# A change to a kernel

A Trainium2 kernel in raw Bass. Each change is traced through the code before it is run; then its result is given, and at the end why.

## The inputs

From the reference program:

~~~python
D_MODEL = 1024
BATCH = 1
SEQ = 256
DEPTH = 2
N_MEM = 256
D_FF = 2816
EPS = 1e-6
GLA_HEADS = 4
GLA_DK = D_MODEL // 2 // GLA_HEADS
GLA_DV = D_MODEL // GLA_HEADS
GLA_GATE_RANK = 16
GLA_GATE_TAU = 16.0
GLA_CHUNK = 64
MLA_HEADS = 8
MLA_Q_RANK = 384
MLA_KV_RANK = 256
MLA_NOPE = 128
MLA_ROPE = 64
MLA_DV = 128
ROPE_BASE = 10000.0
Q_BLOCK = 128
MEM_HEADS = 4
MEM_DH = 128
MEM_Q_WIDTH = MEM_HEADS * MEM_DH
MIX_WIDTH = D_MODEL + MEM_Q_WIDTH
GLA_WIDTHS = (GLA_HEADS * GLA_DK, GLA_HEADS * GLA_DK, GLA_HEADS * GLA_DV,
              GLA_GATE_RANK, GLA_HEADS * GLA_DV, MEM_Q_WIDTH)
GLA_IN = sum(GLA_WIDTHS)
GLA_SPLITS = tuple(int(c) for c in np.cumsum(GLA_WIDTHS)[:-1])
MLA_WIDTHS = (MLA_Q_RANK, MLA_KV_RANK, MLA_ROPE, MEM_Q_WIDTH)
MLA_IN = sum(MLA_WIDTHS)
MLA_SPLITS = tuple(int(c) for c in np.cumsum(MLA_WIDTHS)[:-1])
N_GLA = (DEPTH + 1) // 2
N_MLA = DEPTH // 2
RET_HEADS = 4
RET_QK_DIM = 128
RET_V_DIM = 256
MLSTM_HEADS = 4
MLSTM_QK_DIM = 128
def setup_inputs(seed=0):
    out = dict(first_inputs(seed))
    for name, value in second_inputs(seed + 1).items():
        if name != "x":
            out[name + "_2"] = value
    return out
def setup_inputs(seed=0):
    import zlib
    import numpy as np
    out = dict(_drawn_inputs(seed))
    spreads = {}
    factors = {'ffn1_norm': 3.849,
     'ffn2_norm': 5.106,
     'mix_norm': 2.693,
     'mem_norm': 8.0,
     'memq_norm': 8.0,
     'memk_norm': 8.0,
     'gla_b_alpha': 2.801,
     'gla_out_norm': 5.767,
     'mla_q_norm': 8.0,
     'mla_kv_norm': 8.0,
     'mla_qn_norm': 8.0,
     'mla_qr_norm': 8.0,
     'mla_kn_norm': 8.0,
     'mla_kr_norm': 8.0,
     'b_merge_2': 8.0,
     'conv_b_2': 8.0,
     'ret_norm_g_2': 26.29,
     'mlstm_norm_g_2': 190.991}
    for name, (base, spread) in spreads.items():
        noise = np.random.default_rng([zlib.crc32(name.encode()), seed]).standard_normal(out[name].shape)
        drawn = base * np.exp(spread * noise) if base else spread * noise
        out[name] = __import__('jax').numpy.asarray(drawn.astype(out[name].dtype))
    for name, factor in factors.items():
        out[name] = (out[name] * factor).astype(out[name].dtype)
    return out
~~~

## The kernel

This version passes the check below. Parts that the changes do not touch are left out, as marked.

~~~python
from contextlib import ExitStack
import numpy as np
import concourse.bass as bass
from concourse import mybir
F32 = mybir.dt.float32
F32R = mybir.dt.float32r
BF16 = mybir.dt.bfloat16
U32 = mybir.dt.uint32
ACT = mybir.ActivationFunctionType
ALU = mybir.AluOpType
AX_X = mybir.AxisListType.X
P = 128
T = 256
D = 1024
DT = D // P
FF = 2816
FPAIRS = FF // 256
SLOT = 2048
# ... lines 19 to 25 stand in the diff
GLA_C = 64
GLA_TAU = 16.0
LAYERS = 2
DEEP_ALPHA = (2 * LAYERS) ** 0.25
NEG = -3.0e38
FFN_SLOTS = 3 * FPAIRS
GLA_IN_SLOTS = 1 + 10 + 4
MEM_SLOTS = 2 + 2
MLA_IN_SLOTS = 5
MLA_UP_SLOTS = 3 + 1 + 1
WOUT_SLOTS = 6
PROJ_SLOTS = 4
IN2_SLOTS = 4 + 1 + 4 * 7
PAIRS2 = IN2_SLOTS - 1
_n = [0]
# ... lines 41 to 51 left out
FFN_END = {3: B2, 4: B2 + LAYER2_SLOTS, 5: B2 + 2 * LAYER2_SLOTS}
assert SLOTS % RING == 0 and LAYER2_SLOTS % RING == 0 and B2 % RING == 0
PARAMS = {}
# ... lines 55 to 59 left out
NPARAM = sum(w for _, w in PARAMS.values())
# ... lines 61 to 80 left out
def build(nc, d_slots, d_x, d_mem, d_params, d_params2, d_consts, d_lngb, d_out):
    with ExitStack() as ctx:
# ... lines 83 to 87 left out
        whi = sb("whi", [P, RING, SLOT], F32R)
        wlo = sb("wlo", [P, RING, SLOT], F32R)
# ... lines 90 to 94 left out
        params = sb("params", [P, NPARAM])
# ... lines 96 to 104 left out
        ps = ctx.enter_context(nc.psum_tensor("ps", [P, 8, 512], F32))
# ... lines 106 to 108 left out
        def par(name, i=0):
            o, _ = PARAMS[name]
            return params[:, o + i:o + i + 1]
# ... lines 112 to 138 left out
        loaded = sem("loaded")
        raw_full = [sem(f"raw_full{j}") for j in range(RING)]
        hi_ready, lo_ready, slot_used = sem("hi_ready"), sem("lo_ready"), sem("slot_used")
# ... lines 142 to 144 left out
        ffn_mul, ffn_hh, ffn_hl = sem("ffn_mul"), sem("ffn_hh"), sem("ffn_hl")
        fin_hi, fin_lo, fin_step, fin_sq = sem("fin_hi"), sem("fin_lo"), sem("fin_step"), sem("fin_sq")
        first_sq, first_add = sem("first_sq"), sem("first_add")
        piece_full = [[sem(f"piece{c}_{i}") for i in range(PIECES - 1)] + [raw_full[c]] for c in range(3)]
        x_full = [sem(f"x_full{i}") for i in range(PIECES)]
# ... lines 150 to 172 left out
        down_half, out_half = sem("down_half"), sem("out_half")
        ln_sum, ln_stats, ln_mean, ln_rstd, ln_centred = (
            sem("ln_sum"), sem("ln_stats"), sem("ln_mean"), sem("ln_rstd"), sem("ln_centred"))
# ... lines 176 to 184 left out
        def act_hi(act, c, r=0):
# ... lines 186 to 189 left out
            act.activation(whi[:, j], raw[:, j], ACT.Copy).then_inc(hi_ready, 1)
        def dve_lo(dve, c, r=0):
            j = c % RING
            dve.wait_ge(hi_ready, c + 1 + 3 * r)
            dve.tensor_tensor(wlo[:, j], raw[:, j], whi[:, j].bitcast(F32), ALU.subtract).then_inc(lo_ready, 1)
        PIECE = SLOT // PIECES
        def act_piece_hi(act, c, i):
            act.wait_ge(piece_full[c][i], 16)
            w = slice(i * PIECE, (i + 1) * PIECE)
            act.activation(whi[:, c, w], raw[:, c, w], ACT.Copy).then_inc(hi_ready if i == PIECES - 1 else piece_hi, 1)
        def dve_piece_lo(dve, c, i):
            if i == PIECES - 1:
                dve.wait_ge(hi_ready, c + 1)
            else:
                dve.wait_ge(piece_hi, (PIECES - 1) * c + i + 1)
            w = slice(i * PIECE, (i + 1) * PIECE)
            dve.tensor_tensor(wlo[:, c, w], raw[:, c, w], whi[:, c, w].bitcast(F32), ALU.subtract)\
                .then_inc(lo_ready if i == PIECES - 1 else piece_lo, 1)
        def pe_piece(pe, c, k):
            i, part = divmod(k, DT // PIECES)
            if part == 0:
                if i == PIECES - 1:
                    pe.wait_ge(lo_ready, c + 1)
                else:
                    pe.wait_ge(piece_lo, (PIECES - 1) * c + i + 1)
        def pe_weight(pe, out, j, o, hi, lo, start, stop, n=P):
            pe.matmul(out, whi[:, j, o:o + n], hi, start=start, stop=False, skip_group_check=True)
            pe.matmul(out, whi[:, j, o:o + n], lo, start=False, stop=False, skip_group_check=True)
            return pe.matmul(out, wlo[:, j, o:o + n], hi, start=False, stop=stop, skip_group_check=True)
# ... lines 219 to 231 left out
        def pe_pairs_first(pe, outs, js, ready_hi, ready_lo):
            blocks = [(out[:, m * T:(m + 1) * T], j, m * P) for out, j in zip(outs, js) for m in range(2)]
            for k in range(DT):
                ready_hi(k)
                for b, (out, j, o) in enumerate(blocks):
                    w = slice(k * 256 + o, k * 256 + o + P)
                    pe.matmul(out, whi[:, j, w], in_hi[:, k], start=(k == 0 and b % 2 == 0), stop=False,
                              skip_group_check=True)
                    pe.matmul(out, wlo[:, j, w], in_hi[:, k], start=False, stop=False, skip_group_check=True)
                ready_lo(k)
                for b, (out, j, o) in enumerate(blocks):
                    w = slice(k * 256 + o, k * 256 + o + P)
                    last = pe.matmul(out, whi[:, j, w], in_lo[:, k], start=False, stop=False, skip_group_check=True)
                    if k == DT - 1 and b % 2:
                        last.then_inc(slot_used, 1)
        def pe_pair_tok(pe, out, j, at=range(DT)):
            for t in range(2):
                o = out[:, t * 256:(t + 1) * 256]
                for k in range(DT):
                    w_hi, w_lo = whi[:, j, k * 256:(k + 1) * 256], wlo[:, j, k * 256:(k + 1) * 256]
# ... lines 252 to 256 left out
        def pe_acc_last(pe, j, hi, lo):
            for b in range(4):
                for m in (2 * b, 2 * b + 1):
                    for kk in range(2):
                        last = pe_weight(pe, acc[:, m], j, kk * D + m * P, hi(kk), lo(kk), False, False)
                last.then_inc(acc_bank if b < 3 else slot_used, 1)
        def pe_acc_slot(pe, j, hi, lo, first=False):
            for kk in range(2):
                for m in range(DT):
                    last = pe_weight(pe, acc[:, m], j, kk * D + m * P, hi(kk), lo(kk),
                                     first and kk == 0 and m % 2 == 0, False)
            return last
        def act_split(act, src, hi):
            act.activation(hi, src, ACT.Copy).then_inc(split_hi, 1)
        def dve_split(dve, n, src, hi, lo):
            dve.wait_ge(split_hi, n + 1)
            dve.tensor_tensor(lo, src, hi.bitcast(F32), ALU.subtract).then_inc(split_lo, 1)
# ... lines 274 to 283 left out
        def pe_rms(pe, n, plan, mat=None, squares=None):
            if squares is None:
# ... lines 286 to 288 left out
            for out, tiles in plan:
                for i, t in enumerate(tiles):
                    last = pe.matmul(out, ones if mat is None else mat, t, start=(i == 0), stop=(i == len(tiles) - 1),
                                     skip_group_check=True)
            last.then_inc(rms_pe, 1)
        SQUARE_STEPS = 7
        def pool_squares(pool, n, ready, src, sq, step, done):
            first = n * (SQUARE_STEPS - 1)
            for i in range(4):
# ... lines 298 to 301 left out
                if i:
                    pool.wait_ge(step, first + 2 * i)
                    pool.tensor_tensor(sq[:, 0:2], sq[:, 0:2], v, ALU.add).then_inc(done if i == 3 else step, 1)
# ... lines 305 to 311 left out
        h_hi = sb("h_hi", [P, 2, T], F32R)
        h_lo = sb("h_lo", [P, 2, T], F32R)
        LASTF = FPAIRS - 1
        last_hi, last_lo = in_hi[:, 8:10], in_lo[:, 8:10]
# ... lines 316 to 322 left out
        def pe_ffn(pe, f, c, r3, parts=None, between=None):
# ... lines 324 to 333 left out
            def down(i, s, i3, hi, lo, first=False):
                pe.wait_ge(lo_ready, c + s + 1 + 3 * r3 + 3 * i3)
                pe.wait_ge(ffn_hl, fb + i + 1)
                pe_acc_slot(pe, (c + s) % RING, lambda kk: hi[:, kk], lambda kk: lo[:, kk], first).then_inc(slot_used, 1)
            if is_first(f):
                def ready(k):
                    pe_piece(pe, 0, k)
                    pe.wait_ge(fin_lo, k + 1)
                pe_pair_first(pe, gate0_ps, 0, range(DT), ready).then_inc(slot_used, 1)
                pe_pair_first(pe, up0_ps, 1, range(DT), lambda k: pe_piece(pe, 1, k)).then_inc(slot_used, 1)
            else:
                hi_part, lo_part = parts or (lambda k: pe.wait_ge(fin_hi, DT * f + k + 1),
                                             lambda k: pe.wait_ge(fin_lo, DT * f + k + 1))
                pe.wait_ge(lo_ready, c + 2 + 3 * r3)
                pe_pairs_first(pe, (gate0_ps, up0_ps), (c % RING, (c + 1) % RING), hi_part, lo_part)
            if parts is None:
                pe.wait_ge(fin_sq, f + 1)
                for k in range(2):
                    last = pe.matmul(ffn_sums, ones, sq_ffn[:, k], start=(k == 0), stop=(k == 1), skip_group_check=True)
# ... lines 353 to 358 left out
            down(0, 4, 0, h_hi, h_lo, True)
            peel = PEEL if is_first(f) else 0
            for i in range(1, 1 + peel):
# ... lines 362 to 365 left out
                down(i, 4, i, h_hi, h_lo)
            with pe.Fori(1 + peel, LASTF) as i:
                gate(i + 1, 2, i, gate_ps)
                up(i + 1, 3, i, up_ps)
                down(i, 4, i, h_hi, h_lo)
            pe.wait_ge(lo_ready, c + FFN_SLOTS + 3 * r3)
            pe.wait_ge(ffn_hl, fb + FPAIRS)
            pe_acc_last(pe, (c + FFN_SLOTS - 1) % RING, lambda kk: last_hi[:, kk], lambda kk: last_lo[:, kk])
        x_tok = x[:, :, :].rearrange("p a b -> p (a b)").rearrange("p (t h n) -> p t h n", t=2, h=2)
# ... lines 375 to 388 left out
        def pe_turn_y(pe, m, t):
            for h in range(2):
                pe.wait_ge(y_done, 4 * m + 2 * t + h + 1)
                for k in range(4):
                    last = pe.transpose(turn_bank(m, t, h)[:, k * P:(k + 1) * P], x_tok[:, t, h, k * P:(k + 1) * P], ident)
# ... lines 394 to 399 left out
        def dve_tok_lo(dve, m, t):
            for h in range(2):
                k, a = slice(4 * h, 4 * h + 4), slice(t * P, (t + 1) * P)
# ... lines 403 to 405 left out
        def pe_tok_half(pe, out, w_hi, w_lo, t, m=None, pause=None, then=None):
            a, o = slice(t * P, (t + 1) * P), out[:, t * 256:(t + 1) * 256]
            for g in range(2):
                if m is not None:
                    pe.wait_ge(tok_hi, 4 * m + 2 * t + g + 1)
                for k in range(4 * g, 4 * g + 4):
                    if k == pause:
                        then()
                    w = slice(k * 256, k * 256 + 256)
                    pe.matmul(o, in_hi[:, k, a], w_hi[:, w], start=(k == 0), stop=False, skip_group_check=True)
                    pe.matmul(o, in_hi[:, k, a], w_lo[:, w], start=False, stop=False, skip_group_check=True)
                if m is not None:
                    pe.wait_ge(tok_lo, 4 * m + 2 * t + g + 1)
                for k in range(4 * g, 4 * g + 4):
                    w = slice(k * 256, k * 256 + 256)
                    last = pe.matmul(o, in_lo[:, k, a], w_hi[:, w], start=False, stop=(k == DT - 1), skip_group_check=True)
            return last
        def pe_first_pair(pe, outs, m):
            w = [(first_hi(u), first_lo(u)) for u in range(2)]
            pe_tok_half(pe, outs[0], *w[0], 0, m)
            pe_tok_half(pe, outs[1], *w[1], 0, None, 6, lambda: pe_turn_y(pe, m, 1))
            pe_tok_half(pe, outs[0], *w[0], 1, m).then_inc(slot_used, 1)
            pe_tok_half(pe, outs[1], *w[1], 1).then_inc(slot_used, 1)
        def pe_down_part(pe, j, hi, lo, t, h, first=False):
            o, a = ps[:, 2 * t + h, :], slice(t * P, (t + 1) * P)
            for kk in range(2):
                w = slice(kk * D + h * 512, kk * D + h * 512 + 512)
                pe.matmul(o, hi[:, kk, a], whi[:, j, w], start=(first and kk == 0), stop=False, skip_group_check=True)
# ... lines 434 to 439 stand in the diff
            def gate(i, s, i3):
                pe.wait_ge(lo_ready, c + s + 1 + 3 * i3)
                pe.wait_ge(ffn_silu, fb + i)
                pe_pair(pe, gate_ps, (c + s) % RING).then_inc(slot_used, 1)
            def up(i, s, i3):
                pe.wait_ge(lo_ready, c + s + 1 + 3 * i3)
                pe.wait_ge(ffn_mul, fb + i)
                pe_pair(pe, up_ps, (c + s) % RING).then_inc(slot_used, 1)
            def down(i, s, i3, first=False):
                pe.wait_ge(lo_ready, c + s + 1 + 3 * i3)
                pe.wait_ge(ffn_hl, fb + i + 1)
                for t in range(2):
                    for h in range(2):
                        last = pe_down_part(pe, (c + s) % RING, h_hi, h_lo, t, h, first)
                last.then_inc(slot_used, 1)
            pe.wait_ge(lo_ready, c + 2)
            if m_in is None:
                pe_pairs_first(pe, (gate0_ps, up0_ps), (c % RING, (c + 1) % RING),
                               lambda k: pe.wait_ge(fin_hi, DT * f + k + 1), lambda k: pe.wait_ge(fin_lo, DT * f + k + 1))
                pe.wait_ge(fin_sq, f + 1)
                for k in range(2):
                    last = pe.matmul(ffn_sums, ones, sq_ffn[:, k], start=(k == 0), stop=(k == 1), skip_group_check=True)
# ... lines 462 to 470 left out
            else:
# ... lines 472 to 474 left out
                for kk in range(2):
                    for t in range(2):
                        last = pe.transpose(ps[:, 3, kk * T + t * P:kk * T + (t + 1) * P],
                                            hidden[:, t * 256 + kk * P:t * 256 + (kk + 1) * P], ident)
                last.then_inc(h_turned, 1)
                up(0, 3, 0)
            down(0, 4, 0, True)
            with pe.Fori(1, LASTF - 1) as i:
                gate(i + 1, 2, i)
                up(i + 1, 3, i)
                down(i, 4, i)
            gate(LASTF, 2, LASTF - 1)
            up(LASTF, 3, LASTF - 1)
            s9, s10 = c + FFN_SLOTS - 2, c + FFN_SLOTS - 1
            pe.wait_ge(lo_ready, s9 + 1)
            pe.wait_ge(ffn_hl, fb + LASTF)
            for h in range(2):
                pe_down_part(pe, s9 % RING, h_hi, h_lo, 0, h)
            pe.wait_ge(lo_ready, s10 + 1)
# ... lines 494 to 499 stand in the diff
            pe_down_part(pe, s10 % RING, last_hi, last_lo, 1, 0).then_inc(down_half, 1)
            if m_out is not None:
                pe_turn_y(pe, m_out, 0)
            pe_down_part(pe, s10 % RING, last_hi, last_lo, 1, 1).then_inc(slot_used, 1)
        def wait_down(dve, f, t, h):
            if t == 1 and h == 1:
                dve.wait_ge(slot_used, FFN_END[f])
            else:
                dve.wait_ge(down_half, 3 * (f - 3) + 2 * t + h + 1)
        def act_ffn_in_tile(act, gain, k):
            act.activation(in_hi[:, k], x[:, k], ACT.Copy, scale=par(gain, k)).then_inc(fin_hi, 1)
        def act_ffn_in(act, gain, tiles):
            for k in range(DT):
                tiles(act, k)
                act_ffn_in_tile(act, gain, k)
        def dve_ffn_in(dve, f, gain, k):
            dve.wait_ge(fin_hi, DT * f + k + 1)
            dve.scalar_tensor_tensor(in_lo[:, k], x[:, k], par(gain, k), in_hi[:, k].bitcast(F32), ALU.mult, ALU.subtract)\
                .then_inc(fin_lo, 1)
        def pool_ffn_in(pool, f, tiles):
            pool_squares(pool, f - 1, lambda k: tiles(pool, k), x, sq_ffn, fin_step, fin_sq)
# ... lines 521 to 523 left out
        def dve_first_sum(dve):
            dve.wait_ge(first_sq, 1)
            for i in range(1, 4):
# ... lines 527 to 529 left out
                dve.tensor_tensor(sq_ffn[:, 0:2], sq_ffn[:, 0:2], sq_ffn[:, 2 * i:2 * i + 2], ALU.add)\
                    .then_inc(first_add if i < 3 else fin_sq, 1)
        def act_ffn(act, f, c, r3, normed, after_first=None, then=None):
# ... lines 533 to 541 left out
            def hidden_hi(i, used, hi):
                act.wait_ge(ffn_mul, fb + i + 1)
                if used is not None:
                    act.wait_ge(slot_used, used + c + 3 * r3)
                act.activation(flat(hi), hidden, ACT.Copy).then_inc(ffn_hh, 1)
            if is_first(f):
                act_first_squares(act)
                for i in range(PIECES):
# ... lines 550 to 553 left out
            if normed:
                act_log_exp(act)
                act.wait_ge(fin_sums, f + 1)
                act.activation(stat[:, :], ffn_banks(f)[1], ACT.Ln, scale=1.0 / D, bias=eps[:, 0:1]).then_inc(fin_log, 1)
# ... lines 558 to 561 left out
            if normed:
                hidden_hi(0, None, h_hi)
            else:
                act.wait_ge(h_turned, f - 3)
                act.activation(flat(h_hi), ps[:, 3, :], ACT.Copy).then_inc(ffn_hh, 1)
            peel = PEEL if is_first(f) else 0
            def round(i):
# ... lines 569 to 571 left out
                hidden_hi(i, 2 + 3 * i, h_hi)
# ... lines 573 to 575 left out
            if after_first is not None:
# ... lines 577 to 581 left out
            if f in (3, 4):
                act_first_hi(act, FFN_END[f], 0)
            hidden_hi(LASTF, None, last_hi)
            if then is not None:
                then(act)
            if f in (3, 4):
                act_first_hi(act, FFN_END[f] + 1, 1)
# ... lines 589 to 591 left out
        def dve_ffn(dve, f, c, r3, normed, before_last=None, then=None):
# ... lines 593 to 600 left out
            def mul(i, up_slots, src=up_ps):
# ... lines 602 to 606 left out
                dve.wait_ge(ffn_hl, fb + i)
                dve.tensor_tensor(hidden, silu_t, src, ALU.mult).then_inc(ffn_mul, 1)
            def hidden_lo(i, hi, lo):
                dve.wait_ge(ffn_hh, fb + i + 1)
                src = ps[:, 3, :] if isinstance(i, int) and i == 0 and not normed else hidden
                dve.tensor_tensor(flat(lo), src, flat(hi).bitcast(F32), ALU.subtract).then_inc(ffn_hl, 1)
            if is_first(f):
                dve_first_sum(dve)
                for i in range(PIECES):
# ... lines 616 to 624 left out
            hidden_lo(0, h_hi, h_lo)
            with dve.Fori(1, LASTF) as i:
# ... lines 627 to 630 left out
                hidden_lo(i, h_hi, h_lo)
                dve_lo(dve, c + 4, r3 + i)
            if before_last is not None:
# ... lines 634 to 637 left out
            hidden_lo(LASTF, last_hi, last_lo)
            if then is not None:
                then(dve)
            if f in (3, 4):
                dve_first_lo(dve, FFN_END[f], 0)
# ... lines 643 to 645 left out
        def dve_add(dve, i, slots, scale, then=None):
            for k in range(DT):
# ... lines 648 to 651 left out
                dve.scalar_tensor_tensor(x[:, k], acc[:, k], scale, x[:, k], ALU.mult, ALU.add).then_inc(x_done, 1)
                if then is not None and k:
                    then(k - 1)
            if then is not None:
# ... lines 656 to 671 left out
        def pe_scores(pe, n, b, products):
            for h in range(ATT_HEADS[n]):
                for t in range(2):
                    pairs = products(h, t)
                    for i, (q, k) in enumerate(pairs):
                        last = pe.matmul(att_tile(n, att_ps(n, b), t)[:, h], q, k[:, 0:att_keys(n, t)], start=(i == 0),
                                         stop=(i == len(pairs) - 1), skip_group_check=True)
# ... lines 679 to 688 left out
        def pe_attend(pe, n, b, probs_t, value):
            out, src = banks(b, ATT_HEADS[n] // 2, ATT_HEADS[n], T), att_view(n, probs_t)
            pe.wait_ge(att_act[n], AA("copied"))
            for h in range(ATT_HEADS[n]):
                pe.matmul(out[:, h], value(h, 0), src[:, h, 0:T], start=True, stop=False, skip_group_check=True)
                o = out[:, h, P:T] if n in ATT_MLA else out[:, h]
                last = pe.matmul(o, value(h, 1), src[:, h, T:], start=False, stop=True, skip_group_check=True)
            last.then_inc(att_pe[n], 1)
        def dve_att_max(dve, n, b, probs):
# ... lines 698 to 700 left out
            if n in ATT_MLA:
                dve.tensor_tensor(att_view(n, probs), src, bcast(const("causal"), ATT_HEADS[n]), ALU.add).then_inc(att_masked, 1)
# ... lines 703 to 734 left out
        def dve_att_parts(dve, n, sp, b, k0, at, m):
            dve_split(dve, sp, banks(b, ATT_HEADS[n] // 2, ATT_HEADS[n], T)[:, k0:k0 + m], in_hi[:, at:at + m], in_lo[:, at:at + m])
        def pe_out_part(pe, c, i, at, kk, ms):
            j = (c + i) % RING
            if kk == 0:
                pe.wait_ge(lo_ready, c + i + 1)
            a_hi, a_lo = in_hi[:, at[2 * i + kk]], in_lo[:, at[2 * i + kk]]
            for m in ms:
                last = pe_weight(pe, acc[:, m], j, kk * D + m * P, a_hi, a_lo, i == 0 and kk == 0 and m % 2 == 0, False)
            return last
        def pe_out_last(pe, c, at):
            i = WOUT_SLOTS - 1
            pe.wait_ge(lo_ready, c + i + 1)
            pe_acc_last(pe, (c + i) % RING, lambda kk: in_hi[:, at[2 * i + kk]], lambda kk: in_lo[:, at[2 * i + kk]])
        def pe_out(pe, c, i, at):
            pe.wait_ge(lo_ready, c + i + 1)
            pe_acc_slot(pe, (c + i) % RING, lambda kk: in_hi[:, at[2 * i + kk]], lambda kk: in_lo[:, at[2 * i + kk]])\
# ... lines 752 to 771 left out
        def pe_mem_sums(pe):
            pe.wait_ge(mem_sq_done, 1)
            pe.wait_ge(fin_log, 1)
            for k in range(2):
                last = pe.matmul(mem_sums, ones, mem_sq[:, k], start=(k == 0), stop=(k == 1), skip_group_check=True)
            last.then_inc(mem_sums_done, 1)
        def act_mem_factor(act):
            act_log_exp(act)
            act.wait_ge(mem_sums_done, 1)
            act.activation(stat_mem[:, :], mem_sums, ACT.Ln, scale=1.0 / D, bias=eps[:, 0:1]).then_inc(mem_log, 1)
# ... lines 782 to 805 left out
        def act_mem(act, c, n, e):
# ... lines 807 to 820 left out
            act_rms_factor(act, RMS_MIX[n], sums_main, stat[:, :], D)
# ... lines 822 to 834 left out
        def pool_mix_squares(pool, n):
            pool.wait_ge(mix_sq, 4 * n + 1)
            for i in range(1, 4):
# ... lines 838 to 840 left out
                pool.tensor_tensor(sq_main[:, 0:2], sq_main[:, 0:2], sq_main[:, 2 * i:2 * i + 2], ALU.add)\
# ... lines 842 to 897 left out
        def pe_gla(pe):
# ... lines 899 to 915 left out
            for h in range(HEADS):
                last = pe.matmul(z_ps[:, h], w_alpha[:, h * P:(h + 1) * P], g_low,
                                 start=True, stop=True, skip_group_check=True)
# ... lines 919 to 926 left out
            for h in range(HEADS):
                q0 = h * T
                for t in (1, 0):
                    pe.matmul(ps[:, h, (1 - t) * P:(2 - t) * P], g_ke[:, q0 + t * P:q0 + (t + 1) * P],
                              g_qe[:, q0 + t * P:q0 + (t + 1) * P], start=True, stop=True, skip_group_check=True)
                qi = lambda n: g_qi[:, q0 + n * GLA_C:q0 + (n + 1) * GLA_C]
                pe.matmul(ps[:, h, 256:320], g_k1[:, q0:q0 + P], qi(1), start=True, stop=True, skip_group_check=True)
                pe.matmul(ps[:, h, 320:384], g_k2[:, h], qi(2), start=True, stop=True, skip_group_check=True)
                pe.matmul(ps[:, h, 384:448], g_k3[:, h], qi(3), start=True, stop=True, skip_group_check=True)
                last = pe.matmul(ps[:, h, 448:512], g_k1[:, q0 + P:q0 + 2 * P], qi(3), start=True, stop=True,
                                 skip_group_check=True)
# ... lines 938 to 941 left out
            for h in range(HEADS):
                v = lambda t: g_v[:, t, h * 256:(h + 1) * 256]
                pe.matmul(gla_out(0, h), g_sc[:, h, P:2 * P], v(0), start=True, stop=True, skip_group_check=True)
                pe.matmul(gla_out(1, h), g_sc[:, h, 2 * P:384], v(0), start=True, stop=False, skip_group_check=True)
                last = pe.matmul(gla_out(1, h), g_sc[:, h, 0:P], v(1), start=False, stop=True, skip_group_check=True)
# ... lines 947 to 956 left out
            def out(i, ms):
                for kk in range(2):
                    last = pe_out_part(pe, L0_OUT, i, GLA_OUT_AT, kk, ms)
# ... lines 960 to 1059 left out
        def dve_gla(dve):
# ... lines 1061 to 1067 left out
            for h in range(HEADS):
                last = dve.tensor_scalar(g_z[:, h * T:(h + 1) * T], z_ps[:, h], par("b_alpha", h), None, ALU.add)
# ... lines 1070 to 1074 left out
            dve.tensor_tensor_scan(g_b, const("chunk_scan"), g_z, 0.0, ALU.mult, ALU.add).then_inc(gla_dve, 1)
# ... lines 1076 to 1127 left out
            for t in range(2):
                for h in range(HEADS):
                    last = dve.bn_stats(g_parts[:, 4 * t + h], gla_out(t, h))
# ... lines 1131 to 1138 left out
            dve.tensor_tensor(g_ms[:, :], g_ms[:, :], g_mv[:, :, 1], ALU.add).then_inc(gla_ms, 1)
            lo(13)
            def gated(h):
                dve.wait_ge(evicted, E_IN[0] + S_R + h)
                w = slice(h * 256, (h + 1) * 256)
# ... lines 1144 to 1212 left out
        def pe_mla(pe):
# ... lines 1214 to 1226 left out
            def latent_sums(out, group):
                k0, n, _, dim = group
                for k in range(n):
                    last = pe.matmul(out, ones_half if dim == 64 else ones, m_lat_sq[:, k0 + k], start=(k == 0),
                                     stop=(k == n - 1), skip_group_check=True)
                return last
            c = L1_UP
            def chunk(i):
# ... lines 1235 to 1240 left out
                if i in TOK:
                    places = KV_AT if i < 2 else CQ_AT
                    for t in range(2):
                        o, a = out[:, t * 512:(t + 1) * 512], slice(t * P, (t + 1) * P)
                        for k, at in enumerate(places):
                            first = k * 1024 + 512 * i if i < 2 else k * 512
                            w = slice(first, first + 512)
                            pe.matmul(o, in_hi[:, at, a], whi[:, j, w], start=(k == 0), stop=False)
                            pe.matmul(o, in_hi[:, at, a], wlo[:, j, w], start=False, stop=False)
                            last = pe.matmul(o, in_lo[:, at, a], whi[:, j, w], start=False, stop=(k == len(places) - 1))
# ... lines 1251 to 1255 left out
                else:
                    a = slice((i - 5) * P, (i - 4) * P)
                    for half in range(2):
                        o = out[:, half * 512:half * 512 + 512]
                        for k, at in enumerate(KV_AT):
                            w = slice(k * 1024 + half * 512, k * 1024 + half * 512 + 512)
                            pe.matmul(o, in_hi[:, at, a], whi[:, j, w], start=(k == 0), stop=False)
                            pe.matmul(o, in_hi[:, at, a], wlo[:, j, w], start=False, stop=False)
                            last = pe.matmul(o, in_lo[:, at, a], whi[:, j, w], start=False, stop=(k == 1))
# ... lines 1265 to 1295 left out
            def out(i, kk, ms=range(DT)):
                if kk == 0:
                    pe.wait_ge(split_lo, SPLIT_MEMO[1] + i + 1)
                return pe_out_part(pe, L1_OUT, i, MLA_OUT_AT, kk, ms)
# ... lines 1300 to 1464 left out
        def dve_mla(dve):
# ... lines 1466 to 1472 left out
            def reduce(i):
                dve.wait_ge(mla_sq, i + 1)
                dve.tensor_reduce(tok_ms[:, TOK.index(i)], m_sq[i % 2].rearrange("p (g f) -> p g f", f=P), AX_X, ALU.add)\
# ... lines 1476 to 1517 left out
            for i in range(2):
                r = slice(64 * i, 64 * i + 64)
                last = dve.tensor_tensor(m_kr2[r, i], m_kr[r], m_kr_t[r], ALU.add)
# ... lines 1521 to 1541 left out
            dve.tensor_tensor(m_qr, m_qr, m_qr_t, ALU.add).then_inc(mla_dve, 1)
# ... lines 1543 to 1566 left out
        def pe_scores2(pe, q, k):
            for h in range(HEADS):
                pe.matmul(ps[:, h, 0:P], k[:, h, P:T], q[:, h, P:T], start=True, stop=True, skip_group_check=True)
                last = pe.matmul(ps[:, h, P:384], k[:, h, 0:P], q[:, h, :], start=True, stop=True, skip_group_check=True)
# ... lines 1571 to 1573 left out
        def pe_values2(pe, v, sums=None):
            def both(t, h, w, first, done, tk):
                last = pe.matmul(head_out(t, h), w, v[:, tk, h * 256:(h + 1) * 256], start=first, stop=done,
                                 skip_group_check=True)
                if sums is not None:
                    last = pe.matmul(sums(t, h), w, ones[:, 0:1], start=first, stop=done, skip_group_check=True)
# ... lines 1580 to 1588 left out
        def dve_head_stats(dve, n, rd=None):
            for t in range(2):
                for h in range(HEADS):
                    last = dve.bn_stats(hn_parts[:, 4 * t + h], head_out(t, h))
# ... lines 1593 to 1598 left out
            if rd is None:
# ... lines 1600 to 1609 left out
        def dve_head_shift(dve, n, rd=None):
            dve.wait_ge(hn_r, n + 1)
            if rd is None:
# ... lines 1613 to 1640 left out
        def dve_head_lo(dve, n, sp, gain, k0, m, at):
            dve.wait_ge(split_hi, sp + 1)
# ... lines 1643 to 1646 left out
        LN_SUMS = 12
        ln_parts6 = sb("ln_parts6", [P, 2, 24])
# ... lines 1649 to 1653 left out
        def dve_ln_add(dve, l, i, v, new, t, part):
            dve.scalar_tensor_tensor(v, v, DEEP_ALPHA, new, ALU.mult, ALU.add).then_inc(ln_sum, 1)
            dve.wait_ge(ln_sum, LN_SUMS * l + i)
            dve.bn_stats(ln_parts6[:, t, 6 * part:6 * part + 6], v).then_inc(ln_stats, 1)
# ... lines 1658 to 1663 left out
        def dve_ln_tok(dve, l, which, t, stats, parts):
            q = 4 * l + 2 * which + t
            dve.wait_ge(ln_stats, LN_SUMS * l + stats)
            dve.bn_aggr(ln_mv[:, t], ln_parts6[:, t, 0:6 * parts]).then_inc(ln_mean, 1)
            dve.wait_ge(ln_mean, q + 1)
            dve.wait_ge(gb_loaded[which], 16 * (l + 1))
            g, b = gains[which][:, 0], gains[which][:, 1]
            for h in range(2):
                v = x_tok[:, t, h]
                dve.scalar_tensor_tensor(v, v, ln_mv[:, t, 0:1], g[:, h], ALU.subtract, ALU.mult).then_inc(ln_centred, 1)
            dve.wait_ge(ln_rstd, q + 1)
            for h in range(2):
                v = x_tok[:, t, h]
                dve.wait_ge(ln_centred, 2 * q + h + 1)
                dve.scalar_tensor_tensor(v, v, ln_r[:, t:t + 1], b[:, h], ALU.mult, ALU.add).then_inc(y_done, 1)
# ... lines 1679 to 1697 left out
        def dve_entry(dve, t, h):
            wait_down(dve, 3, t, h)
            dve.wait_ge(x_tok_set, 1)
            v = x_tok[:, t, h]
            dve.scalar_tensor_tensor(v, ps[:, 2 * t + h, :], 0.5, v, ALU.mult, ALU.add).then_inc(y_done, 1)
        def dve_ln2_add(dve, l, t, h):
            wait_down(dve, l + 4, t, h)
            dve_ln_add(dve, l, 9 + 2 * t + h, x_tok[:, t, h], ps[:, 2 * t + h, :], t, h)
        def layer2_pe(pe, l):
            r3 = l * (LAYER2_SLOTS // RING)
            er = l * PAIRS2
            sp = SPLIT_B2 + l * SPLITS2
# ... lines 1710 to 1733 left out
            for i, row in enumerate((ROW_A, ROW_E)):
                for t in range(2):
                    o = 256 + 8 * i + 4 * t
                    last = pe.matmul(ps[:, 7, o:o + 4], rows[0:4, row, t * P:(t + 1) * P], ident[0:4, 0:4],
                                     start=True, stop=True, skip_group_check=True)
# ... lines 1739 to 1765 left out
            def parts(at):
                def ready(k):
                    if k in at:
                        pe.wait_ge(split_lo, sp + at[k])
# ... lines 1770 to 1781 left out
            for k in range(DT):
                ready(k)
                w = slice(k * 256, k * 256 + 256)
                for t in range(2):
                    o, a = ps[:, 0, t * 256:(t + 1) * 256], slice(t * P, (t + 1) * P)
                    pe.matmul(o, in_hi[:, k, a], whi[:, c % RING, w], start=(k == 0 and t == 0), stop=False,
                              skip_group_check=True)
                    pe.matmul(o, in_hi[:, k, a], wlo[:, c % RING, w], start=False, stop=False, skip_group_check=True)
                    last = pe.matmul(o, in_lo[:, k, a], whi[:, c % RING, w], start=False, stop=False, skip_group_check=True)
            last.then_inc(slot_used, 1)
            def out_tile(i, t, pause=None, then=None):
                pe.wait_ge(lo_ready, c + i + 1)
                j = (c + i) % RING
                return pe_tok_half(pe, ps[:, out_bank(i, t), :], whi[:, j], wlo[:, j], t, None, pause, then)
# ... lines 1796 to 1799 left out
            pe.wait_ge(ln_sum, LN_SUMS * l + 4)
# ... lines 1801 to 1803 left out
        def layer2_act(act, l):
# ... lines 1805 to 1812 left out
            def hi(s):
                act_hi(act, B2 + s + 2, r3)
            def copy(s, out, func=ACT.Copy):
                hi(s)
# ... lines 1817 to 1819 left out
            def copy_turned(s):
                hi(s)
                used(s)
                p = slice(2 * (s - S_RQK), 2 * (s - S_RQK) + 2)
# ... lines 1824 to 1826 left out
            def merge_gate(s, out, i):
                used(s)
                for m in range(2):
                    last = act.activation(out[:, 2 * i + m], pair(bank2(s))[:, m], ACT.Sigmoid,
                                          bias=par2(l, "b_merge", (8 if out is gate_b else 0) + 2 * i + m))
# ... lines 1832 to 1840 left out
            hi(0)
# ... lines 1842 to 1849 left out
            hi(S_GATES)
# ... lines 1851 to 1887 left out
            hi(S_GA)
# ... lines 1889 to 1891 left out
            hi(S_GA + 1)
            act_head_norm(act, n + 1, l_o)
            merge_gate(S_GA + 1, gate_a, 1)
            for i in range(2, 4):
                hi(S_GA + i)
                merge_gate(S_GA + i, gate_a, i)
            for i in range(3):
                hi(S_GB + i)
                merge_gate(S_GB + i, gate_b, i)
            act_head_hi(act, n, ret_gain, 0, 4, 8)
            hi(S_GB + 3)
# ... lines 1903 to 1941 left out
        def layer2_dve(dve, l):
# ... lines 1943 to 1945 left out
            sp = SPLIT_B2 + l * SPLITS2
            def lo(s):
                dve_lo(dve, B2 + s + 2, r3)
            def turn(p):
# ... lines 1950 to 1954 left out
                dve.tensor_tensor(v, v, w, ALU.add).then_inc(ret_dve, 1)
            def conv(g):
                dve.wait_ge(evicted, E_B2 + pair2(S_MQK) + g + 1 + er)
                for d in range(4):
                    if d:
                        dve.wait_ge(ml_dve, LD(f"conv{g}_{d - 1}", l))
                    for m in (2 * g, 2 * g + 1):
# ... lines 1962 to 1964 left out
                        else:
                            last = dve.scalar_tensor_tensor(l_c[:, m, d:T], l_qk[:, m, 0:T - d], w, l_c[:, m, d:T],
                                                            ALU.mult, ALU.add)
# ... lines 1968 to 1976 left out
            else:
                dve_ln2_add(dve, l - 1, 1, 0)
                dve_tok_lo(dve, 2 * l, 0)
                dve_ln2_add(dve, l - 1, 1, 1)
                dve_ln_tok(dve, l - 1, 1, 1, 12, 2)
# ... lines 1982 to 1992 left out
            dve.tensor_tensor_scan(rows[0:4, ROW_B], ones_row, rows[0:4, ROW_F], 0.0,
                                   ALU.mult, ALU.add).then_inc(ml_dve, 1)
# ... lines 1995 to 2062 left out
            dve_head_lo(dve, n, sp, ret_gain, 0, 4, 8)
            lo(32)
            dve_head_lo(dve, n, sp + 1, ret_gain, 4, 2, 0)
            dve_head_lo(dve, n, sp + 2, ret_gain, 6, 2, 2)
# ... lines 2067 to 2071 left out
            def mix(i):
# ... lines 2073 to 2077 left out
                dve.tensor_tensor(v, v, w, ALU.add).then_inc(mix_dve, 1)
            def mix_lo(i):
                k = slice(2 * i, 2 * i + 2)
                dve_split(dve, sp + 6 + i, gate_a[:, k], in_hi[:, k], in_lo[:, k])
            OUT_ORDER = ((0, 0), (0, 1), (1, 0), (1, 1), (2, 0), (3, 0), (2, 1), (3, 1))
            def out(i, t):
# ... lines 2084 to 2087 left out
                v = x_tok[:, t, i // 2, (i % 2) * 256:(i % 2 + 1) * 256]
                dve_ln_add(dve, l, OUT_ORDER.index((i, t)) + 1, v, ps[:, out_bank(i, t), t * 256:(t + 1) * 256], t, i)
            dve_lo(dve, B2_RET + 2, r3)
            dve_head_lo(dve, n + 1, sp + 3, ml_gain, 0, 4, 4)
# ... lines 2092 to 2097 left out
            dve_head_lo(dve, n + 1, sp + 4, ml_gain, 4, 2, 8)
            dve_head_lo(dve, n + 1, sp + 5, ml_gain, 6, 2, 10)
# ... lines 2100 to 2117 left out
            out(1, 0)
            out(1, 1)
            dve_first_lo(dve, B2_FFN + 1 + 3 * r3, 1)
            out(2, 0)
            out(3, 0)
            dve_ln_tok(dve, l, 0, 0, 6, 4)
            out(2, 1)
            dve_tok_lo(dve, 2 * l + 1, 0)
            out(3, 1)
            dve_ln_tok(dve, l, 0, 1, 8, 4)
            dve_tok_lo(dve, 2 * l + 1, 1)
            dve_ffn(dve, l + 4, B2_FFN, r3, False)
            for h in range(2):
                dve_ln2_add(dve, l, 0, h)
            dve_ln_tok(dve, l, 1, 0, 10, 2)
# ... lines 2133 to 2141 stand in the diff
            pool.dma_start(m_dram[l], rows[0:4, ROW_M, :]).then_inc(m_stored, 16)
            pool.wait_ge(m_stored, 16 * (l + 1))
            pool.dma_start(m_all, m_dram[l].rearrange("h t -> (h t)").unsqueeze(0).to_broadcast([P, HEADS * T])
                           .rearrange("p (h t) -> p h t", h=HEADS)).then_inc(m_loaded, 16)
            pool.wait_ge(ml_dve, LD("gated", l))
            pool.dma_start(gains[0].rearrange("p a b c -> p (a b c)"), d_lngb[2 * l]).then_inc(gb_loaded[0], 16)
            pool.wait_ge(split_lo, sp + 10)
            pool.dma_start(gains[1].rearrange("p a b c -> p (a b c)"), d_lngb[2 * l + 1]).then_inc(gb_loaded[1], 16)
        block = ctx.enter_context(nc.Block())
        STAGES = ((L0_FFN1, L0_MEM, L0_FFN2, L0_OUT), (L1_FFN1, L1_MEM, L1_FFN2, L1_OUT))
        X_BEFORE = (0, 1, 2, 4)
        def x_tile(f):
            def wait(engine, k):
                if f == 0:
                    if k == 0:
                        engine.wait_ge(loaded, 32)
                else:
                    engine.wait_ge(x_done, DT * X_BEFORE[f] + k + 1)
# ... lines 2160 to 2174 stand in the diff
            sp.dma_start(consts[:, P:], d_consts[0][:, P:]).then_inc(consts_loaded, 16)
            sp.dma_start(params2[:, :], d_params2).then_inc(consts_loaded, 16)
            with sp.Fori(2, SLOTS // RING) as i:
                for j in range(RING):
                    sp.wait_ge(lo_ready, 3 * i + (j - 2))
                    sp.dma_start(raw[:, j], d_slots[bass.ds(3 * i + j, 1)].rearrange("a p n -> p (a n)"))\
                        .then_inc(raw_full[j], 16)
            out = d_out.rearrange("(t p) n -> p t n", p=P)
            y = x[:, :, :].rearrange("p a b -> p (a b)").rearrange("p (t n) -> p t n", t=2)
            last = 4 * 2 * LAYERS
            sp.wait_ge(y_done, last + 2)
            sp.dma_start(out[:, 0], y[:, 0]).then_inc(stored, 16)
            for h in range(2):
                sp.wait_ge(y_done, last + 3 + h)
                sp.dma_start(out[:, 1, 512 * h:512 * h + 512], y[:, 1, 512 * h:512 * h + 512]).then_inc(stored, 16)
# ... lines 2190 to 2196 stand in the diff
            pool_ffn_in(pool, 1, x_tile(1))
            pool_ffn_in(pool, 2, x_tile(2))
            pool.wait_ge(x_done, 3 * DT)
            pool.dma_start(mem, d_mem.rearrange("(k p) t -> p k t", p=P)).then_inc(mem_loaded, 16)
            pool_mix_squares(pool, 1)
            pool_ffn_in(pool, 3, x_tile(3))
            pool.wait_ge(x_done, 5 * DT)
            pool.dma_start(consts[:, NCOMMON:], d_consts[1, :, NCOMMON:]).then_inc(consts2_loaded, 16)
            for l in range(LAYERS):
                layer2_pool(pool, l)
        @block.scalar
        def _(act):
# ... lines 2209 to 2214 stand in the diff
            for i in range(PIECES):
                act_piece_hi(act, 0, i)
                act.wait_ge(x_full[i], 16)
                for k in range(i * DT // PIECES, (i + 1) * DT // PIECES):
                    act_ffn_in_tile(act, "ffn1_norm0", k)
            for i in range(PIECES):
                act_piece_hi(act, 1, i)
            for n, (f1, m, f2, out) in enumerate(STAGES):
                if n:
                    act_ffn_in(act, f"ffn1_norm{n}", x_tile(2 * n))
                act_ffn(act, 2 * n, f1, 0, True, act_mem_factor if n == 0 else None,
                        then=lambda e: act_mem_hi(e, n))
                act_mem(act, m, n, E_MEM[n])
                if n == 0:
                    act_gla(act)
# ... lines 2230 to 2238 left out
        def _(dve):
# ... lines 2240 to 2245 left out
            dve.wait_ge(loaded, 16)
            for i in range(PIECES):
                dve_piece_lo(dve, 0, i)
                dve.wait_ge(x_full[i], 16)
                for k in range(i * DT // PIECES, (i + 1) * DT // PIECES):
                    dve_ffn_in(dve, 0, "ffn1_norm0", k)
            for i in range(PIECES):
                dve_piece_lo(dve, 1, i)
            for n, (f1, m, f2, out) in enumerate(STAGES):
# ... lines 2255 to 2266 left out
                else:
                    dve_entry(dve, 0, 0)
                    dve_entry(dve, 0, 1)
                    dve_first_lo(dve, FFN_END[3] + 1, 1)
# ... lines 2271 to 2274 left out
        def _(pe):
            pe.wait_ge(consts_set, 3)
            for _ in range(WARM):
                pe.matmul(gate_ps, zeros[:, 0:P], zeros[:, :], start=True, stop=True, skip_group_check=True)
# ... lines 2279 to 2320 left out
    before = (i[:, None] <= i[None]).astype(f)
# ... lines 2322 to 2345 left out
def kernel(**inputs):
# ... lines 2347 to 2395 left out
    params = np.concatenate([_columns(vectors[name]) for name in PARAMS], axis=1)
# ... lines 2397 to 2410 left out
    arrays = {"slots": np.stack(slots), "x_t": np.ascontiguousarray(a["x"][0].T), "mem_t": np.ascontiguousarray(a["mem"][0].T),
              "params": np.ascontiguousarray(params), "params2": np.ascontiguousarray(params2), "consts": consts,
# ... lines 2413 to 2415 left out
    args.append(nc.dram_tensor("y", (T, D), F32, kind="ExternalOutput").ap())
# ... lines 2417 to 2419 left out
~~~

## The check

Each version is built for the chip and then run in the instruction-level simulator with its race detector on. The run must end, and the outputs must be finite and agree with the reference within bounds. A version can fail by a data race, a semaphore race, a deadlock, NaN or inf, wrong values, a read of memory that it has not written, or a refusal by the build. The simulator fills memory that was never written with NaN and refuses most reads of bytes that still belong to an earlier tile.

## Change 1, to the kernel above

~~~diff
--- before.py
+++ after.py
@@ -19,7 +19,7 @@
 RING = 3
 WARM = 12
 PIECES = 4
-PEEL = 2
+PEEL = 5
 HEADS = 4
 EPS = 1e-6
 LN_EPS = 1e-5
@@ -434,6 +434,13 @@
                 pe.matmul(o, hi[:, kk, a], wlo[:, j, w], start=False, stop=False, skip_group_check=True)
                 last = pe.matmul(o, lo[:, kk, a], whi[:, j, w], start=False, stop=False, skip_group_check=True)
             return last
+        def pe_down_quarter(pe, o, j, hi, lo, col, first=False):
+            for kk in range(2):
+                w = slice(kk * D + col, kk * D + col + 256)
+                pe.matmul(o, hi[:, kk, P:T], whi[:, j, w], start=(first and kk == 0), stop=False, skip_group_check=True)
+                pe.matmul(o, hi[:, kk, P:T], wlo[:, j, w], start=False, stop=False, skip_group_check=True)
+                last = pe.matmul(o, lo[:, kk, P:T], whi[:, j, w], start=False, stop=False, skip_group_check=True)
+            return last
         def pe_ffn_tok(pe, f, c, m_in, m_out):
             fb = f * FPAIRS
             up0_ps, ffn_sums = ffn_banks(f)
@@ -494,6 +501,14 @@
             pe.wait_ge(ffn_hl, fb + LASTF + 1)
             for h in range(2):
                 pe_down_part(pe, s10 % RING, last_hi, last_lo, 0, h).then_inc(down_half, 1)
+            if f == 5:
+                pe_down_part(pe, s9 % RING, h_hi, h_lo, 1, 0)
+                pe_down_part(pe, s10 % RING, last_hi, last_lo, 1, 0).then_inc(down_half, 1)
+                pe_down_quarter(pe, ps[:, 3, 0:256], s9 % RING, h_hi, h_lo, 512)
+                pe_down_quarter(pe, ps[:, 3, 0:256], s10 % RING, last_hi, last_lo, 512).then_inc(down_half, 1)
+                pe_down_quarter(pe, ps[:, 6, 0:256], s9 % RING, h_hi, h_lo, 768, True).then_inc(slot_used, 1)
+                pe_down_quarter(pe, ps[:, 6, 0:256], s10 % RING, last_hi, last_lo, 768).then_inc(slot_used, 1)
+                return
             for h in range(2):
                 last = pe_down_part(pe, s9 % RING, h_hi, h_lo, 1, h)
             last.then_inc(slot_used, 1)
@@ -2133,9 +2148,23 @@
             if l < LAYERS - 1:
                 dve_first_lo(dve, FFN_END[l + 4] + 1, 1)
             else:
+                def stats(q):
+                    dve.bn_stats(ln_parts6[:, 1, 6 * q:6 * q + 6], x_tok[:, 1, q // 2, (q % 2) * 256:(q % 2 + 1) * 256])\
+                        .then_inc(ln_stats, 1)
                 for h in range(2):
-                    dve_ln2_add(dve, l, 1, h)
-                dve_ln_tok(dve, l, 1, 1, 12, 2)
+                    v = x_tok[:, 1, h]
+                    dve.wait_ge(down_half, 3 * (l + 1) + 3 + h)
+                    dve.scalar_tensor_tensor(v, v, DEEP_ALPHA, ps[:, 2 + h, :], ALU.mult, ALU.add).then_inc(ln_sum, 1)
+                    dve.wait_ge(ln_sum, LN_SUMS * l + 11 + h)
+                    stats(2 * h)
+                    if h == 0:
+                        stats(1)
+                v = x_tok[:, 1, 1, 256:512]
+                dve.wait_ge(slot_used, FFN_END[l + 4])
+                dve.tensor_tensor(v, v, ps[:, 6, 0:256], ALU.add).then_inc(ln_sum, 1)
+                dve.wait_ge(ln_sum, LN_SUMS * l + 13)
+                stats(3)
+                dve_ln_tok(dve, l, 1, 1, 14, 4)
         def layer2_pool(pool, l):
             sp = SPLIT_B2 + l * SPLITS2
             pool.wait_ge(ml_dve, LD("m", l))
@@ -2160,15 +2189,12 @@
             return wait
         @block.sync
         def _(sp):
-            sp.dma_start(params[:, :], d_params).then_inc(loaded, 16)
             for c in range(3):
                 for i in range(PIECES):
                     w = slice(i * PIECE, (i + 1) * PIECE)
                     sp.dma_start(raw[:, c, w], d_slots[c][:, w]).then_inc(piece_full[c][i], 16)
-                    if c == 0:
-                        n = DT // PIECES
-                        sp.dma_start(x[:, i * n:(i + 1) * n, :],
-                                     d_x[i * n * P:(i + 1) * n * P].rearrange("(k p) t -> p k t", p=P)).then_inc(x_full[i], 16)
+                    if c == 0 and i == 0:
+                        sp.dma_start(params[:, :], d_params).then_inc(loaded, 16)
             for j in range(RING):
                 sp.wait_ge(lo_ready, 1 + j)
                 sp.dma_start(raw[:, j], d_slots[RING + j]).then_inc(raw_full[j], 16)
@@ -2190,7 +2216,7 @@
             sp.wait_ge(stored, 48)
         @block.gpsimd
         def _(pool):
-            pool.wait_ge(fin_lo, DT)
+            pool.wait_ge(ffn_hl, 2)
             pool.dma_start(mem, d_mem.rearrange("(k p) t -> p k t", p=P)).then_inc(mem_loaded, 16)
             pool_mem_squares(pool)
             pool_mix_squares(pool, 0)
@@ -2209,6 +2235,10 @@
             def act_x_tok(e):
                 e.wait_ge(x_turned, 1)
                 e.activation(x[:, :, :].rearrange("p a b -> p (a b)"), banks(0, 4, 2048), ACT.Copy).then_inc(x_tok_set, 1)
+            for i in range(PIECES):
+                n = DT // PIECES
+                act.dma_start(x[:, i * n:(i + 1) * n, :],
+                              d_x[i * n * P:(i + 1) * n * P].rearrange("(k p) t -> p k t", p=P)).then_inc(x_full[i], 16)
             act.wait_ge(consts_set, 3)
             act.activation(stat[:, 0:1], eps[:, 0:1], ACT.Copy)
             act.wait_ge(loaded, 16)
~~~

### Trace

1. The hunks, in order.
 - `PEEL` goes from 2 to 5; it sets how many FFN rounds are unrolled for `is_first(f)`.
 - `pe_down_quarter` is new: a 256-column down product for token half 1 (`P:T`), into a given PSUM slice.
 - `pe_ffn_tok`, `f == 5`: a new tail on banks 2, 3 and 6, semaphores `down_half` and `slot_used`, then `return`.
 - `layer2_dve`, last layer: the t=1 adds and statistics change (`ln_sum`, `ln_stats`, `ln_parts6`, bank 6).
 - `sync`: the x pieces leave the queue; params moves after the first weight piece.
 - `gpsimd`: the memory load waits on `ffn_hl` 2 rather than `fin_lo` 8.
 - `scalar`: the four x DMAs are now issued there.

2. `PEEL`. On PE, `peel = PEEL if is_first(f) else 0`, a python loop over 1..5, then `pe.Fori(1 + peel, LASTF)` with LASTF = 10, so trips 6..9. Before the change it was 1..2, then 3..9. ACT uses the same `peel`. DVE has `with dve.Fori(1, LASTF)` without a peel. Could the unrolled body differ in semaphore counts? PE's peeled `down(i, 4, i, h_hi, h_lo)` equals the looped call; the rest of the peeled body (lines 362 to 365) is left out, but it reads as gate, up and something else. Pieces inserted by a `between` at particular i would sit in the omitted lines. ACT's `round(i)` is one function for both forms. Each index 1..9 is visited once in either version, so slot 3·i and counts agree. Ring index `(c + s) % RING` does not involve i. Closed as far as printed lines show.

3. New tail operands. `hi[:, kk, P:T]` has 128 columns as stationary, `whi[:, j, w]` is 256 wide as moving, and the output `ps[:, 3, 0:256]` is [128, 256] in one bank. For col 512: w = kk·1024+512 .. +768; col 768: +768..+1024. Both kk stay under SLOT 2048. Legal sizes, F32R operands as in `pe_down_part`.

4. Which bank holds which part? `pe_down_part` writes `ps[:, 2 * t + h, :]`: t=1,h=0 is bank 2, h=1 is bank 3, where weight columns are h·512. Earlier rounds accumulated all 512 columns of bank 3 from slots before s9. The new tail adds s9 and s10 for columns 512..767 into bank 3 columns 0..255, and puts columns 768..1023 of s9 and s10 in bank 6 columns 0..255, with `start` on s9's kk=0 first matmul. Bank 3 columns 256..511 hold rounds 0..8 only. The sum of bank 3 and bank 6 is complete: DVE computes v·ALPHA + bank 3, then adds bank 6 to columns 256..511. Values right.

5. Is bank 6 free at that moment? The FFN uses banks for gate, up, and `ffn_banks(f)`; banks 0..3 are acc here. Which of 4..7 is `gate_ps` and `up_ps` is in omitted lines; pairs are 512 fp32, one bank each. If bank 6 is `up_ps`, `gate_ps` or the first gate's bank, its last reader must finish first. Just before, PE waited `pe.wait_ge(ffn_hl, fb + LASTF + 1)`, which follows `mul(LASTF)` (reads `up_ps`), silu (reads `gate_ps`) and the final hidden products. So all FFN readers of any gate or up bank are done: `hidden_lo(LASTF)` waits `ffn_hh`, which waits `ffn_mul` LASTF+1, and mul used silu's output. Does anything else use bank 6 then? With f = 5, `m_out` presumably None, and `turn_bank` transposes belong to earlier m. `start=True` clears bank 6's bits over all quadrants; no other group is open there. Free.

6. Does the PE still write the bank that DVE reads? DVE reads bank 2 after `down_half` reaches 3·(l+1)+3+h. With l=1, h=0: 9. `wait_down` for f=5, t=1, h=0 is 3·2+2+0+1 = 9: the same. Counts: f=3 gives 3, f=4 gives 3, f=5 gives two for t=0 (7, 8), then bank 2 (9), then bank 3 (10). For h=1 the wait is 10. PE's later matmuls go to bank 6, so bank 3 is quiet while DVE reads. The bank 2 read overlaps PE on bank 3. No collision. The `down_half` increments come from PE in order, so no wait can be met early.

7. `slot_used`. The old tail made two increments, s9 and s10; the new also makes two, on the bank-6 quarters. Is slot s9 released only after its last reader? The s9 quarter for 768 is s9's last use, PE completes in order. `FFN_END[5]` = B2 + 2·LAYER2_SLOTS, met by the last increment. So bank 6 is complete when DVE passes. Both quarters' stationary `h_hi`, `last_hi` live: f=5 is last, nothing overwrites.

8. DVE last stage. Numbers: LN_SUMS=12, l=1. `ln_sum` before: entries 1..10 of layer 1 (eight from out, two from t=0), so 22. First stt gives 23; wait 12+11 = 23. Then `stats(0)`, `stats(1)`: `ln_stats` 23, 24. Second stt gives 24, wait 24, `stats(2)`: 25. Then after the add: 25, wait 12+13 = 25, `stats(3)`: 26. `dve_ln_tok(..., 14, 4)` waits 12+14 = 26 and aggregates `0:24`. ln_parts6 is [P,2,24], so 6·4 fits. Equal counts of 256 each. `stats(2)` reads columns 512..767 of v, untouched by the later add; stats(3) reads 768..1023 after it.

9. Does the add order after the stt? `tensor_tensor(v, v, ps[:, 6, 0:256])` reads v's second half written by the h=1 stt; `ln_sum` 24 was awaited. One PSUM input, legal. `ln_parts6[:, 1]` columns 12..23 previously used by the layer's first LN with `dve_ln_tok(dve, l, 0, 1, 8, 4)`, whose aggregate ended at `ln_mean`, awaited. Any other waiter on `ln_sum` or `ln_stats` beyond 24 is absent, since l=1 is last. ACT's rstd keys on `ln_mean`, still q+1. The final `y_done` counts stay at two per t, so `last + 3 + h` holds.

10. x loads on the ACT queue. `x_full[i]` is one semaphore per piece, waited at 16 by ACT and DVE. The former order had params first on the sync queue; `loaded` 16 is still awaited by ACT and DVE before use. x tiles: does anyone read x without `x_full`? In `x_tile(0)`, `if k == 0: engine.wait_ge(loaded, 32)` asks 32; `loaded` gets 16, so that path is unused for f=0, since ACT starts at `if n:` and pool from f=1. The first squares are by `act_first_squares` on ACT, after its `x_full` waits. `dve_ffn_in` reads x after `x_full`. Raw pieces each have own semaphores. The DMAs precede `act.wait_ge(consts_set, 3)`, no cycle; the sync queue waits on nothing earlier. consts loads are unchanged.

11. `pool.wait_ge(ffn_hl, 2)` replaces `fin_lo` 8. Could this deadlock? `pool_mem_squares` yields `mem_sq_done`, needed by `pe_mem_sums` and `act_mem_factor` as `after_first` on ACT in FFN 0. `ffn_hl` = 2 arrives after `hidden_lo(1)`, round 1. If `pe_mem_sums` or `act_mem_factor` sat before round 1's hidden, it would cycle. On ACT, `if after_first is not None` is printed after `round` and its trips begin, at lines 573 to 581, i.e. after peeled rounds; the PEEL of 5 moves that after round 5. PE's `between` shows at lines 353 to 358 or 362 to 370; `pe_mem_sums` waits `mem_sq_done` and `fin_log`. If PE calls it before `down(0, ...)`, or before round 1's products, the pool would wait on round 1 and PE on the pool.

12. Placing it: `down(0, 4, 0, h_hi, h_lo, True)` is followed by `for i in range(1, 1 + peel)`, whose omitted four lines hold gate, up and two more, consistent with `if i == peel and between: between()` ahead of `down(i)`. At i = 5, rounds 1..4 are complete; `ffn_hl` for round 1 was needed by `down(1)`. With PEEL at 5, the mem sums land far after `ffn_hl` 2. The paired changes of PEEL and this wait agree. DVE has no mem wait in its FFN loop. Does a bank conflict arise, `mem_sums` overlapping the FFN banks? Its place relative to the round is as before, only a later round. Does dropping `fin_lo` lose an order? `ffn_hl` 2 comes from DVE after all its `fin_lo` increments, so it implies the older wait.

13. Forecast. No certain fault is found. The riskiest access is bank 6 with `start=True`, closed by `pe.wait_ge(ffn_hl, fb + LASTF + 1)`; next the pool's later load, whose consumer's position is omitted but fits PEEL. A pass is expected.

Verdict before the run: it passes the check (chance of passing: 77 in 100).

### Result

The version passed the check. It also gave the right result on a Trainium2 chip.

## Why change 1 passed

A near version failed with a data race:

~~~text
PsumBankConflict: PSUM bank conflict (core 0): DVE READ(ps) and the earlier PE WRITE(ps) both use PSUM bank 3, partitions 0-31, and nothing orders them: the earlier instruction is PE instruction #15539 and engine DVE is only synchronized with PE instructions through #15533.
Prior Instruction I-14730 :  PE Matmult out=[dt.float32@ps_set+1792:[[4096, 128], [1, 256]]] in=[dt.float32r@whi_set+5888:[[6144, 128], [1, 256]], dt.float32r@in_lo_set+2432:[[3072, 128], [1, 128]]] start_tensor_calc=False stop_tensor_calc=False tile_size=(128, 128) tile_position=(0, 0)  update:S[slot_used]++1
[cut]
~~~

From that version to this one (the hunks that bear on the fault; one other is left out):

~~~diff
--- before.py
+++ after.py
@@ -495,4 +502,12 @@
             for h in range(2):
                 pe_down_part(pe, s10 % RING, last_hi, last_lo, 0, h).then_inc(down_half, 1)
+            if f == 5:
+                pe_down_part(pe, s9 % RING, h_hi, h_lo, 1, 0)
+                pe_down_part(pe, s10 % RING, last_hi, last_lo, 1, 0).then_inc(down_half, 1)
+                pe_down_quarter(pe, ps[:, 3, 0:256], s9 % RING, h_hi, h_lo, 512)
+                pe_down_quarter(pe, ps[:, 3, 0:256], s10 % RING, last_hi, last_lo, 512).then_inc(down_half, 1)
+                pe_down_quarter(pe, ps[:, 6, 0:256], s9 % RING, h_hi, h_lo, 768, True).then_inc(slot_used, 1)
+                pe_down_quarter(pe, ps[:, 6, 0:256], s10 % RING, last_hi, last_lo, 768).then_inc(slot_used, 1)
+                return
             for h in range(2):
                 last = pe_down_part(pe, s9 % RING, h_hi, h_lo, 1, h)
@@ -501,16 +516,5 @@
             if m_out is not None:
                 pe_turn_y(pe, m_out, 0)
-            if m_out is None and f == 5:
-                for q in range(2):
-                    o = ps[:, 3, q * 256:(q + 1) * 256]
-                    for kk in range(2):
-                        w = slice(kk * D + 512 + q * 256, kk * D + 768 + q * 256)
-                        pe.matmul(o, last_hi[:, kk, P:T], whi[:, s10 % RING, w], start=False, stop=False, skip_group_check=True)
-                        pe.matmul(o, last_hi[:, kk, P:T], wlo[:, s10 % RING, w], start=False, stop=False, skip_group_check=True)
-                        last = pe.matmul(o, last_lo[:, kk, P:T], whi[:, s10 % RING, w], start=False, stop=False,
-                                         skip_group_check=True)
-                    last.then_inc(slot_used if q else down_half, 1)
-            else:
-                pe_down_part(pe, s10 % RING, last_hi, last_lo, 1, 1).then_inc(slot_used, 1)
+            pe_down_part(pe, s10 % RING, last_hi, last_lo, 1, 1).then_inc(slot_used, 1)
         def wait_down(dve, f, t, h):
             if t == 1 and h == 1:
@@ -2145,11 +2149,20 @@
                 dve_first_lo(dve, FFN_END[l + 4] + 1, 1)
             else:
-                for q in range(4):
-                    if q == 3:
-                        dve.wait_ge(slot_used, FFN_END[l + 4])
-                    else:
-                        dve.wait_ge(down_half, 3 * (l + 1) + (3, 3, 4)[q])
-                    v = x_tok[:, 1, q // 2, (q % 2) * 256:(q % 2 + 1) * 256]
-                    dve_ln_add(dve, l, 11 + q, v, ps[:, 2 + q // 2, (q % 2) * 256:(q % 2 + 1) * 256], 1, q)
+                def stats(q):
+                    dve.bn_stats(ln_parts6[:, 1, 6 * q:6 * q + 6], x_tok[:, 1, q // 2, (q % 2) * 256:(q % 2 + 1) * 256])\
+                        .then_inc(ln_stats, 1)
+                for h in range(2):
+                    v = x_tok[:, 1, h]
+                    dve.wait_ge(down_half, 3 * (l + 1) + 3 + h)
+                    dve.scalar_tensor_tensor(v, v, DEEP_ALPHA, ps[:, 2 + h, :], ALU.mult, ALU.add).then_inc(ln_sum, 1)
+                    dve.wait_ge(ln_sum, LN_SUMS * l + 11 + h)
+                    stats(2 * h)
+                    if h == 0:
+                        stats(1)
+                v = x_tok[:, 1, 1, 256:512]
+                dve.wait_ge(slot_used, FFN_END[l + 4])
+                dve.tensor_tensor(v, v, ps[:, 6, 0:256], ALU.add).then_inc(ln_sum, 1)
+                dve.wait_ge(ln_sum, LN_SUMS * l + 13)
+                stats(3)
                 dve_ln_tok(dve, l, 1, 1, 14, 4)
         def layer2_pool(pool, l):
~~~

The risk lies in the f == 5 tail: DVE reads part of token half 1 while PE still computes the rest. In this version `pe_down_quarter(pe, ps[:, 3, 0:256], s10 % RING, last_hi, last_lo, 512).then_inc(down_half, 1)` is PE's last write to bank 3. The remaining 256 columns go to `ps[:, 6, 0:256]`, and DVE reads that only after `dve.wait_ge(slot_used, FFN_END[l + 4])`. The split sum is joined by `dve.tensor_tensor(v, v, ps[:, 6, 0:256], ALU.add)`.

The near version put both quarters in `o = ps[:, 3, q * 256:(q + 1) * 256]` and released the first through `down_half`. The message's output offset 1792 is 3·512 + 256, so bank 3, second quarter. Its `update:S[slot_used]++1` marks the last matmul of q = 1. DVE was ordered through #15533, and the write is #15539: six matmuls later, exactly one quarter. The DVE instruction is cut from the message; likely it is the read of bank 3's first quarter, after `down_half` 10.

The deciding rule is in the message and in the Trainium skill's PSUM page: conflicts go by bank and 32-partition quadrant, so disjoint columns do not help.

The trace in hindsight. The forecast was right. Step 6 decided it, with steps 4 and 5: `down_half` 10 is followed only by bank 6 writes, and the two banks together hold the full sum.

Recounted: `down_half` 7, 8, 9, 10; `ln_sum` 23, 24, 25; `ln_stats` up to 26 against 12 + 14.

Steps 2, 11 and 12 rested on left-out lines (the peeled body, where the memory sums sit), and step 12's "omitted four lines hold gate, up and two more" is a guess. Step 5 could not see which bank `gate_ps` and `up_ps` take. The pass settles these for this version: no deadlock from `pool.wait_ge(ffn_hl, 2)` and no conflict on bank 6. The chip gave the right result too.

To carry over. When a change releases part of a PSUM result early to another engine, check that the producer's remaining writes go to a different bank (or different partition quadrants) or are ordered after that engine's read, and do not merely go to other columns. If the rest moves to another bank, check that bank's last readers, its `start` flag and that the pieces add up to the full sum.
